# A change to a kernel

A Trainium2 kernel in Tile. Each change is traced through the code before it is run; then its result is given, and at the end why.

## The inputs

From the reference program:

~~~python
D_MODEL = 1024
BATCH = 1
SEQ = 1024
DEPTH = 1
MIX_WIDTH = D_MODEL
GMLP_WIDTH = MIX_WIDTH // 2
RWKV_WIDTH = MIX_WIDTH - GMLP_WIDTH
HEAD_DIM = 64
GMLP_HEADS = GMLP_WIDTH // HEAD_DIM
RWKV_HEADS = RWKV_WIDTH // HEAD_DIM
CHUNK = 128
DECAY_LORA = 32
ICLR_LORA = 32
GATE_LORA = 96
RWKV_PROJ = 3 * RWKV_WIDTH + DECAY_LORA + ICLR_LORA + GATE_LORA
IN_WIDTH = 2 * GMLP_WIDTH + RWKV_PROJ
N_GROUPS = 4
EXPERTS_PER_GROUP = 8
N_EXPERTS = N_GROUPS * EXPERTS_PER_GROUP
TOP_K = 2
EXPERT_HIDDEN = 512
MOE_BLOCK = 128
RMS_EPS = 1e-6
LN_EPS = 1e-5
GN_EPS = 64e-5
kernel_name = "hybrid_gmlp_rwkv7_hmoe_block"
~~~

The reference program's inputs, by name, type and shape:

~~~text
x: float32 [1, 1024, 1024]
c: float32 [1, 1024]
ada_w: float32 [1, 1024, 6144]
ada_b: float32 [1, 6144]
norm1_g: float32 [1, 1024]
w_in: float32 [1, 1024, 2720]
gmlp_ln_w: float32 [1, 512]
gmlp_ln_b: float32 [1, 512]
gmlp_ws: float32 [1, 8, 128, 128]
gmlp_bs: float32 [1, 8, 128]
rwkv_mu: float32 [1, 1696]
rwkv_w0: float32 [1, 512]
rwkv_w2: float32 [1, 32, 512]
rwkv_a0: float32 [1, 512]
rwkv_a2: float32 [1, 32, 512]
rwkv_g2: float32 [1, 96, 512]
rwkv_k_k: float32 [1, 512]
rwkv_k_a: float32 [1, 512]
rwkv_r_k: float32 [1, 8, 64]
rwkv_gn_w: float32 [1, 512]
rwkv_gn_b: float32 [1, 512]
w_out: float32 [1, 1024, 1024]
norm2_g: float32 [1, 1024]
router_group_w: float32 [1, 1024, 4]
router_group_b: float32 [1, 4]
router_expert_w: float32 [1, 1024, 32]
router_expert_b: float32 [1, 32]
moe_w_gate: float32 [1, 32, 1024, 512]
moe_w_up: float32 [1, 32, 1024, 512]
moe_w_down: float32 [1, 32, 512, 1024]
final_norm_g: float32 [1024]
~~~

## The kernel

This version passes the check below. Parts that the changes do not touch are left out, as marked.

~~~python
import itertools
import math
from contextlib import ExitStack, nullcontext
import concourse.bass as bass
import concourse.tile as tile
from concourse import mybir
from concourse.masks import make_identity
from concourse._compat import with_exitstack
F32 = mybir.dt.float32
F32R = mybir.dt.float32r
I32 = mybir.dt.int32
AF = mybir.ActivationFunctionType
OP = mybir.AluOpType
AX = mybir.AxisListType
PSUM = bass.MemoryType.PSUM
DRAM = bass.MemoryType.DRAM
P = 128
D = 1024
S = 1024
KT = D // P
NT = S // P
GW = 512
HD = 64
C = 64
NC_ = S // C
NEXP = 32
NG = 4
EPG = 8
GATE = 96
FH = 512
# ... lines 31 to 41 stand in the diff
RMS_EPS = 1e-6
LN_EPS = 1e-5
GN_EPS = 64e-5
W_GR, W_SOLVE, W_CH = 1.4, 10.0, 0.7
@with_exitstack
def hybrid_block(ctx, tc, a, out):
    nc = tc.nc
    ctx.enter_context(nc.allow_non_contiguous_dma(reason="column layouts"))
    def mm_(*a_, **k_):
        nc.tensor.matmul(*a_, **k_)
    def tr_(*a_, **k_):
        nc.tensor.transpose(*a_, **k_)
    const = ctx.enter_context(tc.tile_pool(name="const", bufs=1))
    dram = ctx.enter_context(tc.tile_pool(name="dram", bufs=1, space=DRAM))
    psmm = ctx.enter_context(tc.tile_pool(name="psmm", bufs=2, space=PSUM))
    pst = ctx.enter_context(tc.tile_pool(name="pst", bufs=2, space=PSUM))
    psc = ctx.enter_context(tc.tile_pool(name="psc", bufs=3, space=PSUM))
    psy = ctx.enter_context(tc.tile_pool(name="psy", bufs=1, space=PSUM))
# ... lines 60 to 65 stand in the diff
    tabd = dram.tile([NEXP * CAP, 2], I32, name="tabd")
    def mm512():
        return psmm.tile([P, 512], F32, name="mm")
    def c512():
        return psc.tile([P, 512], F32, name="pch")
    def t512():
        return pst.tile([P, 512], F32, name="tt")
    ident = const.tile([P, P], F32, name="ident")
    make_identity(nc, ident)
    ones = const.tile([P, P], F32, name="ones")
    nc.vector.memset(ones, 1.0)
# ... lines 77 to 86 left out
    nc.gpsimd.affine_select(out=up, in_=ones, pattern=[[1, P]], compare_op=OP.is_ge, fill=0.0,
                            base=0, channel_multiplier=-1)
    ups = const.tile([P, P], F32, name="ups")
    nc.gpsimd.affine_select(out=ups, in_=ones, pattern=[[1, P]], compare_op=OP.is_gt, fill=0.0,
                            base=0, channel_multiplier=-1)
    gmask = const.tile([P, P], F32, name="gmask")
    for h in range(2):
        r = slice(h * 64, h * 64 + 64)
# ... lines 95 to 97 left out
    nc.vector.tensor_reduce(hmask, ident.rearrange("p (a b) -> p a b", b=32)[:, :, 16:32], axis=AX.XY, op=OP.add)
    ccol = const.tile([P, 16], F32, name="ccol")
    with tc.tile_pool(name="cr", bufs=1, side="right") as cr:
# ... lines 101 to 103 left out
        pv = t512()
# ... lines 105 to 108 left out
    nrow = sum(n for _, n in VN) + 2
# ... lines 110 to 119 left out
    def rsqrt_small(dst, src, scale, eps, n):
        nc.vector.tensor_scalar(dst, src, scale, eps, op0=OP.mult, op1=OP.add)
        nc.gpsimd.tensor_tensor(dst, dst, nhalf[:, :n], op=OP.pow)
# ... lines 123 to 126 left out
    def small_loads():
        with tc.tile_pool(name="vr", bufs=1) as vr:
# ... lines 129 to 139 left out
            pv = t512()
# ... lines 141 to 145 left out
    def lora_weights():
        with tc.tile_pool(name="lr", bufs=1) as lr:
            for i, nm in enumerate(("rwkv_w2", "rwkv_a2")):
# ... lines 149 to 165 left out
    xp = right.enter_context(tc.tile_pool(name="xp", side="right", bufs=2))
# ... lines 167 to 170 left out
    def ada_section(s, pool, bufs, ahead=2):
        aws = [ada_load(s, k, pool, bufs) for k in range(ahead)]
        yield 0.1
        pm = mm512() if s == 1 else psy.tile([P, 512], F32, name="py")
# ... lines 175 to 198 left out
        two = lambda v: v.rearrange("p (j i) -> p j i", i=2)
# ... lines 200 to 213 left out
        def add(self, src, fn, room=None):
# ... lines 215 to 257 left out
    H, Z, V = {}, {}, {}
# ... lines 259 to 261 left out
    def x_transposes():
        def load(t):
            xt = xp.tile([P, D], F32, name="aw", bufs=2)
            nc.sync.dma_start(xt, xv[4 + t])
            return xt
        xt = load(0)
        yield
        for t in range(4):
# ... lines 270 to 279 left out
            if t < 3:
                xt = load(t + 1)
# ... lines 282 to 355 left out
    def unit_prelude(q):
# ... lines 357 to 364 left out
        for ct in range(4):
# ... lines 366 to 368 left out
            r_, k_, v_ = [Z[hf, ct, i][:, qs] for i in range(3)]
# ... lines 370 to 430 left out
        nc.gpsimd.tensor_tensor(yn, yn, rv.unsqueeze(2).to_broadcast([P, 8, HD]), op=OP.mult)
# ... lines 432 to 458 left out
    def rwkv_unit(q):
# ... lines 460 to 532 left out
        for u in range(32):
            for b, r in enumerate((lo, hi)):
                r16 = slice(r.start, r.start + 16)
                mm_(pt[r, u * 16:(u + 1) * 16], GM[r16, u, 32 * b:32 * b + 32], AY[r16, u, 0:16], start=True, stop=True,
                    skip_group_check=True)
# ... lines 538 to 546 left out
        for u in range(32):
            for b, r in enumerate((lo, hi)):
                r16 = slice(r.start, r.start + 16)
                mm_(pt[r16, u * 16:(u + 1) * 16], Y[r, u, :], GM[r, u, 32 * b + 16:32 * b + 32], start=True, stop=True,
                    skip_group_check=True)
# ... lines 552 to 574 left out
        def evacuate(dst, src, flip=False):
            for i, (s_, eng) in enumerate(halves):
                s_ = halves[1 - i][0] if flip else s_
                if eng is nc.vector:
                    eng.tensor_copy(dst[:, s_], src[:, s_])
                else:
                    eng.activation(dst[:, s_], src[:, s_], AF.Copy)
        X["buf"] = [ec.tile([P, 33, 32], F32, name=f"s{i}").rearrange("p a b -> p (a b)") for i in range(2)]
        pr, one = akv(0)
        for hd in heads:
            one(*hd)
        py = None
        for c in range(4):
# ... lines 588 to 590 left out
            if c % 2 == 0:
                py = psy.tile([P, 512], F32, name="py")
            t0 = (c % 2) * 64
            def out_state(l):
                mm_(py[t0:t0 + 64, l * P:(l + 1) * P], AR[l][:, c, 1, :], S_old[:, l, :], start=(l == 0),
                                 stop=False, skip_group_check=True)
            if not first:
                for l in range(4):
                    mm_(pr[64:128, l * P:(l + 1) * P], AR[l][:, c, 0, :], S_old[:, l, :], start=False, stop=True,
                                     skip_group_check=True)
# ... lines 601 to 604 left out
            if not first:
# ... lines 606 to 608 left out
                if cg < NC_ - 1:
                    for h in range(2):
                        r = slice(64 * h, 64 * h + 64)
                        nc.vector.tensor_tensor(Sdec[r], S_old[r, :, r], PC[r, :, c:c + 1].to_broadcast([64, 4, HD]), op=OP.mult)
            yield W_CH
            pu = c512()
            pr, one = akv(c + 1) if c < 3 else (None, lambda *hd: None)
            for l, h, r, o in heads:
                mm_(pu[64:128, o], GM[64:128, l * 8 + 2 * c + h, 0:64], R[64:128, o], start=True, stop=True)
# ... lines 618 to 620 left out
            if cg < NC_ - 1:
                pS = c512()
                for l, h, r, o in heads:
                    mm_(pS[r, l * HD:(l + 1) * HD], KB[l][:, c, r], VU[:, c, o], start=True, stop=True)
                for h in range(2):
                    r = slice(64 * h, 64 * h + 64)
                    p_ = pS[r, 0:256].rearrange("p (l d) -> p l d", l=4)
                    if first:
                        nc.vector.tensor_copy(S_new[r, :, r], p_)
                    else:
                        nc.vector.tensor_tensor(S_new[r, :, r], Sdec[r], p_, op=OP.add)
            for l, h, r, o in heads:
                mm_(py[t0:t0 + 64, o], GM[:, l * 8 + 2 * c + h, 64:128], VU[:, c, o],
                                 start=(first and l + h == 0), stop=True, skip_group_check=True)
            if c % 2:
                bg.append(group_norm(q, X, py, c // 2))
                next(bg[-1])
            yield W_CH
    O = {}
    TS = 32 * max(CAPS)
    tabT = const.tile([64, TS], F32, name="tabT")
    slotno = const.tile([P, TS], F32, name="slotno")
    Mall = const.tile([P, NT, 2, NEXP], F32, name="Mall")
    rks = const.tile([P, NT, 2], F32, name="rks")
    keyc = const.tile([64, NEXP + 1], F32, name="keyc")
    posc = const.tile([64, 2, NEXP], F32, name="posc")
    ecol = const.tile([64, 1], F32, name="ecol")
    rkc = const.tile([64, NEXP], F32, name="rkc")
    acol = const.tile([P, 1], F32, name="acol")
    def sort_consts():
        imp = dict(allow_small_or_imprecise_dtypes=True)
        nc.gpsimd.iota(ecol, pattern=[[0, 1]], base=0, channel_multiplier=1, **imp)
# ... lines 653 to 655 left out
        nc.gpsimd.iota(keyc[:, 0:NEXP], pattern=[[1, NEXP]], base=0, channel_multiplier=0, **imp)
        nc.vector.tensor_copy(keyc[:, NEXP:NEXP + 1], ecol)
        big_ = posc[:, 0, :]
        for c_ in (slice(0, NEXP), slice(NEXP, NEXP + 1)):
            v_ = big_[:, 0:c_.stop - c_.start]
            nc.vector.tensor_scalar(v_, keyc[:, c_], float(FIXED + 1 - NEXP), 0.0, op0=OP.add, op1=OP.max)
            nc.vector.tensor_scalar(keyc[:, c_], keyc[:, c_], -1.0, float(NEXP - 1), op0=OP.mult, op1=OP.add)
            nc.vector.scalar_tensor_tensor(keyc[:, c_], v_, float(2 ** 17), keyc[:, c_], op0=OP.mult, op1=OP.add)
        F = FIXED
        mid = lambda t: t[:, F + 2:F + 27].rearrange("p (j c) -> p j c", c=5)
        nc.gpsimd.iota(rkc, pattern=[[1, NEXP]], base=0, channel_multiplier=0, **imp)
        for i, n, base in ((F, 1, F + 16), (F + 1, 1, F + 5), (F + 27, 2, F + 27)):
            nc.gpsimd.iota(rkc[:, i:i + n], pattern=[[1, n]], base=base, channel_multiplier=0, **imp)
        for c, step, base in ((0, 1, F), (1, 2, F + 17), (2, 2, F + 6), (3, 2, F + 18), (4, 2, F + 7)):
            nc.gpsimd.iota(mid(rkc)[:, :, c], pattern=[[step, 5]], base=base, channel_multiplier=0, **imp)
        nc.gpsimd.iota(mid(rkc)[:, 0:2, 0], pattern=[[1, 2]], base=F + 1, channel_multiplier=0, **imp)
        nc.gpsimd.iota(mid(rkc)[:, 2:3, 0], pattern=[[1, 1]], base=F, channel_multiplier=0, **imp)
        caps = posc[:, 1, :]
        nc.vector.memset(caps, 96.0)
        for v, n in ((caps[:, F:F + 1], 2), (caps[:, F + 27:], 2), (mid(caps)[:, :, 1], 2), (mid(caps)[:, :, 3], 2),
                     (mid(caps)[:, :, 0], 4), (mid(caps)[:, 2:3, 0], 6)):
# ... lines 677 to 682 stand in the diff
    ebase = const.tile([P, NEXP], F32, name="ebase")
    desc = const.tile([P, EPG], F32, name="desc")
    tokid = const.tile([P, NT], I32, name="tokid")
    tokf = const.tile([P, NT], F32, name="tokf")
    def big(i, shape=(P, D), dt=F32):
        return O["op" if i == 0 else "big2" if i in (1, 2, 4, 5, 6, 7) else "big"].tile(list(shape), dt, name=f"b{i}")
    turn = {}
    def big_of(name, *ids):
        turn[name] = turn.get(name, -1) + 1
        return big(ids[turn[name] % len(ids)])
    x1_tile = lambda: big_of("x1", 4, 5, 6, 7)
    gy_tile = lambda: big(3).rearrange("p (t f) -> p t f", t=4)
    soh_tile = lambda: O["op"].tile([P, 4 * TS], F32, name="soh", bufs=1)
    xm_tile = lambda dt=F32: O["op"].tile([P, D], dt, name="xm", bufs=2)
    aw_tile = lambda: O["big"].tile([P, D], F32, name="aw", bufs=2)
    def outproj_setup():
# ... lines 699 to 701 left out
        for _ in range(2):
# ... lines 703 to 706 left out
        nc.gpsimd.dma_start(O["gate1"], modd[0:1, :].to_broadcast([P, D]))
        nc.gpsimd.memset(tabT[0:32], float(S))
# ... lines 709 to 712 left out
    def router_setup():
        op = O["op"]
        nc.vector.memset(Mrun, 0.0)
        nc.gpsimd.iota(ebase, pattern=[[CAP, NEXP]], base=0, channel_multiplier=0, allow_small_or_imprecise_dtypes=True)
        nc.gpsimd.iota(desc, pattern=[[-1, EPG]], base=EPG, channel_multiplier=0, allow_small_or_imprecise_dtypes=True)
        nc.gpsimd.iota(tokid, pattern=[[P, NT]], base=0, channel_multiplier=1)
        nc.gpsimd.iota(tokf, pattern=[[P, NT]], base=-S, channel_multiplier=1, allow_small_or_imprecise_dtypes=True)
        nc.gpsimd.iota(slotno, pattern=[[1, TS]], base=0, channel_multiplier=0, allow_small_or_imprecise_dtypes=True)
        sort_consts()
        for i_, nm in enumerate(("A2", "sh2")):
# ... lines 723 to 727 left out
        nc.gpsimd.dma_start(O["RB"][:, 0:NG], a["router_group_b"].to_broadcast([P, NG]))
        nc.gpsimd.dma_start(O["RB"][:, NG:], a["router_expert_b"].to_broadcast([P, NEXP]))
        n2g = aw_tile()
        nc.gpsimd.dma_start(n2g, a["norm2_g"].to_broadcast([P, D]))
        for i_, nm in enumerate(("sh2", "A2")):
            nc.gpsimd.dma_start(O[nm], modd[1 + i_:2 + i_, :].to_broadcast([P, D]))
# ... lines 734 to 736 left out
        pt = t512()
# ... lines 738 to 743 left out
        pt = t512()
        for k in range(KT):
            mm_(pt[0:1, 0:NG + NEXP], mcol[:, k:k + 1], O["RW"][:, k, :], start=(k == 0), stop=(k == KT - 1))
        crow = soh[0:1, 0:NG + NEXP]
        nc.vector.tensor_tensor(crow, pt[0:1, 0:NG + NEXP], O["RB"][0:1, :], op=OP.add)
        pt = t512()
        mm_(pt[:, 0:NG + NEXP], ones[0:1, :], crow, start=True, stop=True)
        nc.vector.tensor_copy(O["RB"], pt[:, 0:NG + NEXP])
        nc.vector.tensor_tensor(O["RW"], O["RW"], mcol[:, 8:16].unsqueeze(2).to_broadcast([P, KT, NG + NEXP]), op=OP.mult)
# ... lines 753 to 759 left out
    def outproj_a():
        for t in range(2):
            O["ya"].append(tuple(big(8 + 2 * t + i, (P, KT, P), F32R) for i in range(2)))
# ... lines 763 to 771 left out
        for t in range(6):
            x1 = x1_tile() if t < 4 else xm_tile()
            nc.scalar.dma_start(x1, xv[t])
            x1s.append(x1)
# ... lines 776 to 778 left out
        def part(cg, q, wh, wl):
            if q == 0:
                box["pz"] = [mm512(), mm512(), t512()]
            pz = box["pz"]
            cs = slice(cg * 256, cg * 256 + 256)
            for t in range(6):
                yh, yl = O["ya"][t]
                o = pz[t // 2][:, (t % 2) * 256:(t % 2) * 256 + 256]
                for kk in range(2):
                    k = 2 * q + kk
                    for j, (h_, w_) in enumerate(((yh, wh), (yh, wl), (yl, wh))):
                        mm_(o, h_[:, k, :], w_[:, kk, :], start=(t % 2 == 0 and k == 0 and j == 0),
                                         stop=(k == KT - 1 and j == 2), skip_group_check=True)
                yield 0.65
            if q < 3:
                return
            for i in range(3):
                if i % 2 == 0:
                    gy = gy_tile()
                g_ = gy[:, 2 * (i % 2):2 * (i % 2) + 2, :]
                nc.vector.tensor_tensor(g_, pz[i].rearrange("p (t f) -> p t f", t=2),
                                        O["gate1"][:, cs].unsqueeze(1).to_broadcast([P, 2, 256]), op=OP.mult)
                for t in range(2):
                    x1 = x1s[2 * i + t]
                    nc.gpsimd.tensor_tensor(x1[:, cs], x1[:, cs], g_[:, t, :], op=OP.add)
            if cg == 1:
                router_setup()
            if cg % 2:
                for r_ in rows:
                    yield from r_.half(cg // 2)
            yield 0.1
# ... lines 810 to 816 left out
    def outproj_pair(pair, source):
        box = {}
        def part(nh, k, wh, wl):
            if k == 0:
                box["po"] = [(c512 if pair and nh else mm512)() for _ in range(2)]
            if nh == 0 and k == 2:
                x1s = []
                for i in range(2):
                    x1s.append(x1_tile())
                    nc.sync.dma_start(x1s[i], xv[4 + 2 * pair + i])
                box["rows"] = Rows(4 + 2 * pair, x1s)
            for i in range(2):
                yh, yl = O["yb"][i]
                for j, (y_, w_) in enumerate(((yh, wh), (yh, wl), (yl, wh))):
                    mm_(box["po"][i], y_[:, k, :], w_[:, 0, :], start=(k == 0 and j == 0),
                                     stop=(k == KT - 1 and j == 2))
                yield 0.65
            if k < KT - 1:
                return
            ns = slice(nh * 512, nh * 512 + 512)
            gy = gy_tile()
            for i in range(2):
                g_ = gy[:, 2 * i:2 * i + 2, :].rearrange("p a f -> p (a f)")
                x1 = box["rows"].x1[i]
                nc.vector.tensor_tensor(g_, box["po"][i], O["gate1"][:, ns], op=OP.mult)
                nc.vector.tensor_tensor(x1[:, ns], x1[:, ns], g_, op=OP.add)
            if nh == 0:
                yield from box["rows"].half(0)
            yield 0.1
# ... lines 846 to 889 left out
    def expert_counts():
# ... lines 891 to 893 left out
        rank, sums = st_[:, 3 * NEXP + 1:3 * NEXP + 2], st_[:, 3 * NEXP + 2:3 * NEXP + 4]
# ... lines 895 to 903 left out
        def run():
            pc = t512()
            mm_(pc[0:64, 0:NEXP], ones[:, 0:64], Mrun[:, 0], start=True, stop=True)
            for h in range(2):
                mm_(pc[32 * h:32 * h + 32, NEXP:NEXP + 1], Mrun[:, 0], ones[:, 0:1], start=True, stop=True,
                    skip_group_check=True)
# ... lines 910 to 917 left out
            pi, pw = t512(), psy.tile([P, 512], F32, name="py")
# ... lines 919 to 925 left out
        def limits():
# ... lines 927 to 933 left out
            mm_(pc[:, NEXP:3 * NEXP], ones[0:32, :], dg.rearrange("p i e -> p (i e)"), start=True, stop=True,
                skip_group_check=True)
# ... lines 936 to 938 left out
    class Rows:
# ... lines 940 to 942 left out
        def half(self, nh, ps_=t512):
# ... lines 944 to 951 left out
            for i in range(2):
                nc.scalar.activation(junk[:, i * 512:(i + 1) * 512], self.x1[i][:, nh * 512:(nh + 1) * 512], AF.Square,
                                     accum_out=self.ss[:, i, nh:nh + 1])
# ... lines 955 to 972 left out
        def tail(self, second_half=False):
# ... lines 974 to 976 left out
            r2 = T([P, 2], "r2")
# ... lines 978 to 982 left out
            def first_max(xin, n, nm):
                m_, b_ = T([P, 2], nm + "m"), T([P, 2], nm + "b")
# ... lines 985 to 987 left out
                nc.vector.tensor_tensor(q_, xin, bc(m_), op=OP.is_equal)
                nc.vector.tensor_tensor(q_, q_, desc[:, EPG - n:EPG].unsqueeze(1).to_broadcast([P, 2, n]), op=OP.mult)
                nc.vector.tensor_reduce(b_, q_, axis=AX.X, op=OP.max)
                nc.vector.tensor_tensor(q_, q_, bc(b_), op=OP.is_equal)
                return m_, q_
            self.norm(r2)
# ... lines 994 to 996 left out
            nc.vector.tensor_tensor(se, L[:, :, NG:].rearrange("p i (g e) -> p i g e", g=NG),
                                    og.unsqueeze(3).to_broadcast([P, 2, NG, EPG]), op=OP.mult)
            sl = T([P, 2, EPG], "sl")
            nc.vector.tensor_reduce(sl, se.rearrange("p i g e -> p i e g"), axis=AX.X, op=OP.add)
# ... lines 1001 to 1003 left out
            for j, o_ in enumerate((o1, o2)):
                nc.vector.tensor_tensor(M[:, :, j], og.unsqueeze(3).to_broadcast([P, 2, NG, EPG]),
                                        o_.unsqueeze(2).to_broadcast([P, 2, NG, EPG]), op=OP.mult)
# ... lines 1007 to 1011 left out
            pp = t512()[:, 0:2 * NEXP].rearrange("p (i e) -> p i e", i=2)
            mm_(pp, ups, Mc, start=True, stop=False)
            mm_(pp, ones, Mrun, start=False, stop=True)
# ... lines 1015 to 1018 left out
            nc.vector.tensor_tensor(ex[:, :, 0:NG], L[:, :, 0:NG], gm.unsqueeze(2).to_broadcast([P, 2, NG]), op=OP.subtract)
# ... lines 1020 to 1022 left out
            nc.vector.tensor_reduce(sg, ex[:, :, 0:NG], axis=AX.X, op=OP.add)
# ... lines 1024 to 1029 left out
            nc.vector.tensor_copy(ent[:, :, :, 0], tokid[:, t:t + 2].unsqueeze(2).to_broadcast([P, 2, 2]))
            val = O["op"].tile([P, 2, 2, 2, NEXP], F32, name="val", bufs=1)
            for j in range(2):
                nc.vector.tensor_tensor(val[:, :, j, 0], M[:, :, j], tokf[:, t:t + 2].unsqueeze(2).to_broadcast([P, 2, NEXP]), op=OP.mult)
                nc.vector.tensor_tensor(val[:, :, j, 1], M[:, :, j], entf[:, :, j, 1:2].to_broadcast([P, 2, NEXP]), op=OP.mult)
# ... lines 1035 to 1038 left out
            nc.vector.tensor_reduce(rk, jk, axis=AX.X, op=OP.add)
            oh = soh_tile().rearrange("p (i a b) -> p i a b", i=2, a=2)
            for i in range(2):
                for j in range(2):
                    nc.vector.tensor_scalar(oh[:, i, j], slotno, rk[:, i, j:j + 1], None, op0=OP.is_equal)
            yield
            pt = t512()[0:64, 0:TS]
            for i in range(2):
                for j in range(2):
                    mm_(pt, val[:, i, j].rearrange("p a e -> p (a e)"), oh[:, i, j], start=(i + j == 0), stop=(i + j == 2))
# ... lines 1049 to 1052 left out
            nc.vector.tensor_tensor(jk, M, ebase.unsqueeze(1).unsqueeze(1).to_broadcast([P, 2, 2, NEXP]), op=OP.mult)
            nc.vector.tensor_reduce(slf, jk, axis=AX.X, op=OP.add)
            sli = slis[:, t:t + 2]
            nc.vector.tensor_tensor(sli, slf, rk, op=OP.add)
            for i in range(2):
                for j in range(2):
                    def scatter(i=i, j=j):
                        tc.keep_in_program_order(nc.gpsimd.indirect_dma_start(
                            out=tabd, out_offset=bass.IndirectOffsetOnAxis(ap=sli[:, i, j:j + 1], axis=0), in_=ent[:, i, j, :],
                            in_offset=None))
                    scatters.append(scatter)
            yield
            for i in range(2):
                (nc.gpsimd if t >= 4 else nc.sync).dma_start(x1d[(t + i) * P:(t + i + 1) * P, :], self.x1[i])
    WT = gp.tile([P, 8, P], F32, name="WT")
    bsb = gp.tile([P, 4, P], F32, name="bsb")
    def gmlp_consts():
        for h in range(8):
            nc.scalar.dma_start(bsb[64 * (h % 2):64 * (h % 2) + 64, h // 2, :], a["gmlp_bs"][h:h + 1, :].to_broadcast([64, P]))
        for g in range(2):
            pt = mm512()
            wr = xp.tile([P, D], F32, name="aw", bufs=2)[:, 0:512].rearrange("p (h s) -> p h s", h=4)
            nc.scalar.dma_start(wr, a["gmlp_ws"][4 * g:4 * g + 4].rearrange("h t s -> t h s"))
            for i in range(4):
                tr_(pt[:, i * P:(i + 1) * P], wr[:, i, :], ident)
            nc.vector.tensor_tensor(WT[:, 4 * g:4 * g + 4, :], pt.rearrange("p (a f) -> p a f", a=4),
                                    up.unsqueeze(1).to_broadcast([P, 4, P]), op=OP.mult)
            yield 0.5
        tabi = xp.tile([P, D], I32, name="aw", bufs=2)[:, 0:768].rearrange("p (n c) -> p n c", c=2)
        nc.gpsimd.memset(tabi, 0)
        nc.gpsimd.iota(tabi.rearrange("p (a b) c -> p a b c", a=3)[:, :, :, 0], pattern=[[0, 3], [1, P]], base=S,
                       channel_multiplier=0)
        nc.gpsimd.dma_start(tabd.rearrange("(p n) c -> p n c", p=P), tabi)
        zt_ = xp.tile([P, D], F32, name="aw", bufs=2)
# ... lines 1087 to 1093 stand in the diff
            mm_(pt[64 * (h % 2):64 * (h % 2) + 64, (h // 2) * P:(h // 2 + 1) * P], ones[:, 0:64], WT[:, h, :],
                             start=True, stop=True)
        for i in range(4):
            nc.vector.scalar_tensor_tensor(bsb[:, i, :], pt[:, i * P:(i + 1) * P], col("gmlp_ln_b", i), bsb[:, i, :],
                                           op0=OP.mult, op1=OP.add)
    def v_jobs(hf):
        box = {}
        def part(cg, q, wh, wl):
            hh, hl = H[hf]
            if q == 0:
                box["pz"] = [mm512() for _ in range(2)]
                if cg == 0:
                    V[hf] = gp.tile([P, 4, GW], F32, name="v")
            pz, v = box["pz"], V[hf]
            for t in range(4):
                ts_ = slice(t * P, (t + 1) * P)
                o = pz[t // 2][:, (t % 2) * 256:(t % 2) * 256 + 256]
                for kk in range(2):
                    k = 2 * q + kk
                    for j, (h_, w_) in enumerate(((hh, wh), (hh, wl), (hl, wh))):
                        mm_(o, h_[k // 2][:, k % 2, ts_], w_[:, kk, :], start=(t % 2 == 0 and k == 0 and j == 0),
                                         stop=(k == KT - 1 and j == 2), skip_group_check=True)
                yield 0.65
            if q < 3:
                return
            for t in range(4):
                nc.scalar.activation(v[:, t, cg * 256:(cg + 1) * 256], pz[t // 2][:, (t % 2) * 256:(t % 2) * 256 + 256],
                                     AF.Gelu_apprx_tanh)
            if cg == 0:
                return
            for t in range(4):
                st = gp.tile([P, 6], F32, name="lst", bufs=2)
                mv = gp.tile([P, 2], F32, name="lmv", bufs=2)
                rv = gp.tile([P, 1], F32, name="lrv", bufs=2)
                nc.vector.bn_stats(st, v[:, t, :])
                nc.vector.bn_aggr(mv, st)
                rsqrt_small(rv, mv[:, 1:2], 1.0, LN_EPS, 1)
                nc.vector.tensor_scalar(v[:, t, :], v[:, t, :], mv[:, 0:1], rv, op0=OP.subtract, op1=OP.mult)
        for cg in range(2):
            for q in range(4):
                stream.add(w_in[:, 2 * q:2 * q + 2, GW + cg * 256:GW + (cg + 1) * 256],
                           lambda hi, lo, cg=cg, q=q: part(cg, q, hi, lo))
    def u_jobs(hf):
        for i in range(4):
            def done(ps, i=i):
# ... lines 1139 to 1141 left out
                px = mm512()
                for t in range(4):
                    for hh_ in range(2):
                        h = 2 * i + hh_
                        mm_(px[64 * hh_:64 * hh_ + 64, t * P:(t + 1) * P], v[:, t, h * HD:(h + 1) * HD],
# ... lines 1147 to 1149 left out
                nc.vector.scalar_tensor_tensor(mx, px.rearrange("p (a f) -> p a f", a=4), col("gmlp_ln_w", i),
                                               bsb[:, i, :].unsqueeze(1).to_broadcast([P, 4, P]), op0=OP.mult, op1=OP.add)
# ... lines 1152 to 1154 left out
    with tc.tile_pool(name="xs", bufs=1, side="right") as xs:
# ... lines 1156 to 1159 left out
        for t in range(4):
            xt = xs.tile([P, D], F32, name="xt", bufs=4)
            nc.scalar.dma_start(xt, xv[t])
            norm_x(xt)
            for g in range(2):
                pt = c512()
                for i in range(4):
                    k = 4 * g + i
                    tr_(pt[:, i * P:(i + 1) * P], xt[:, k * P:(k + 1) * P], ident)
                nc.scalar.activation(xT[:, 4 * g:4 * g + 4, t * P:(t + 1) * P], pt.rearrange("p (k t) -> p k t", k=4), AF.Copy)
            for _ in range(2):
                next(secs[0], None)
        for s_ in secs:
            for _ in s_:
# ... lines 1174 to 1187 left out
    def at_mark(fn):
        marks.append((len(stream.jobs), fn))
# ... lines 1190 to 1203 left out
        for i, (_, _, room) in enumerate(stream.jobs):
# ... lines 1205 to 1280 left out
    class Ring:
        def __init__(self):
            self.pools = [ctx.enter_context(tc.tile_pool(name="wa", bufs=RING_A))]
            self.n, self.tiles, self.jobs = 0, {}, []
        def new(self):
            i, self.n = self.n % (RING_A + RING_B), self.n + 1
            return self.pools[i >= RING_A].tile([P, 4096], F32, name="wt")
        def load(self, upto):
            while self.n < min(upto, len(self.jobs)):
                i, fn = self.n, self.jobs[self.n]
                self.tiles[i] = self.new()
# ... lines 1292 to 1294 left out
    ring = Ring()
    dyn = lambda v, i: v[bass.ds(i, 1)].rearrange("e p k f -> (e p) k f")
    at = lambda v, e: v[e] if isinstance(e, int) else dyn(v, e)
    def gu_job(e, q):
        def load(w_):
            w4 = w_.rearrange("p (a k f) -> p a k f", a=2, k=4)
            for i, v in enumerate((gview, uview)):
# ... lines 1302 to 1309 left out
    y_, *wo_ = [ring.pools[0].tile([P, 4096], F32, name="wt") for _ in range(3)]
    O["yr"] = y_[:, 0:2048]
# ... lines 1312 to 1314 left out
    for i in range(4):
# ... lines 1316 to 1319 left out
        O["wo"].append(w_)
    first = [NEXP - 1 - i for i in range(FIXED)]
    uses = {}
    def use_order(n, e, e_before):
        uses[n] = (len(ring.jobs), len(ring.jobs) + 1)
        ring.jobs += [gu_job(e, 0), gu_job(e, 1)]
        if n:
            uses[n - 1] += (len(ring.jobs),)
            ring.jobs.append(d_job(e_before))
    for n in range(FIXED):
        use_order(n, first[n], first[n - 1])
    ring.load(1)
    O["extra"] = 1
    for _ in fill:
        pass
    ring.load(RING_A)
    outs.close()
    hw_.__exit__(None, None, None)
    ring.pools.append(ctx.enter_context(tc.tile_pool(name="wb", bufs=RING_B, side="right")))
    ap_ = ctx.enter_context(tc.tile_pool(name="ap", bufs=2, side="right"))
    cnt, eid, idx, wrep = O["counts"]
    gate2 = O["gate2"]
    xgs = [ap_.tile([P, D], F32, name=f"xg{i}", bufs=1) for i in range(3)]
    h2q = h2d.rearrange("t (a f) -> (t a) f", a=4)
    class Block:
        def __init__(self, ix, wt, ng, put):
            self.ix, self.wt, self.ng, self.put = ix, wt, ng, put
        turn = 0
        def gather(self):
            skip = dict(bounds_check=4 * S - 1, oob_is_err=False) if Block.turn >= 3 else {}
            self.xg = xgs[Block.turn % 3]
            Block.turn = Block.turn + 1
            for g in range(self.ng):
                tc.keep_in_program_order(nc.gpsimd.indirect_dma_start(
                    out=self.xg[:, 256 * g:256 * g + 256], out_offset=None, in_=h2q,
                    in_offset=bass.IndirectOffsetOnAxis(ap=self.ix(g), axis=0), **skip))
        def operand(self):
            self.xT = ap_.tile([P, 4, KT, 32], F32, name="xT")
            Block.last = nc.vector.transpose(self.xT[:, 0:self.ng].rearrange("p g k t -> p (g k t)"), self.xg[:, 0:256 * self.ng])
        def gate_up(self, w):
            ps = [mm512() for _ in range(0, self.ng, 2)]
            for k in range(KT):
                w4 = w[k // 4].rearrange("p (a k f) -> p a k f", a=2, k=4)[:, :, k % 4, :]
                for g in range(self.ng):
                    for h in range(4):
                        r = slice(32 * h, 32 * h + 32)
                        mm_(ps[g // 2][r, (g % 2) * 256:(g % 2) * 256 + 256], self.xT[:, g, k, :],
                            w4[:, :, 128 * h:128 * h + 128], start=(k == 0 and g % 2 == 0), stop=(k == KT - 1),
                            skip_group_check=True)
            sg = ap_.tile([P, 4, P], F32, name="sg")
            self.sp = ap_.tile([P, 4, P], F32, name="sp")
            for g0 in range(0, self.ng, 2):
                m = min(2, self.ng - g0)
# ... lines 1373 to 1378 left out
        def act(self):
            self.aT = ap_.tile([P, 4, P], F32, name="aT")
            nc.vector.transpose(self.aT[:, 0:self.ng, :].rearrange("p g t -> p (g t)"),
                                self.sp[:, 0:self.ng, :].rearrange("p g t -> p (g t)"))
        def down(self, w):
            po = [c512() for _ in range(0, self.ng, 2)]
            w3 = w.rearrange("p (k f) -> p k f", k=4)
            for k in range(4):
                for g in range(self.ng):
                    for h in range(4):
                        r = slice(32 * h, 32 * h + 32)
# ... lines 1390 to 1403 stand in the diff
            for g0 in range(0, CAPS[i], 4):
# ... lines 1405 to 1410 stand in the diff
    for b_ in positions[0].blocks:
        b_.operand()
    assert FIXED == 3 and CAPS[0:3] == [3] * 3
    with tc.issue_after(Block.last.ins):
        for t_ in xgs:
            nc.vector.memset(t_[:, 768:1024], 0.0)
        O["limits"]()
    ovt = ap_.tile([1, 3, OVM + 1], I32, name="ovt", bufs=1)
    novt = ap_.tile([1, 1], I32, name="novt", bufs=1)
# ... lines 1420 to 1426 stand in the diff
        thr = lt[:, 0:8 * NEXP].rearrange("p (a b) -> p a b", a=NEXP)
        nc.gpsimd.iota(thr, pattern=[[0, NEXP], [P, 8]], base=0, channel_multiplier=0, allow_small_or_imprecise_dtypes=True)
        nc.vector.tensor_tensor(thr, over.unsqueeze(2).to_broadcast([P, NEXP, 8]), thr, op=OP.is_gt)
        nc.vector.tensor_reduce(nb, thr, axis=AX.X, op=OP.add)
        nc.vector.tensor_tensor_scan(en, ones[:, 0:NEXP], nb, 0.0, op0=OP.mult, op1=OP.add)
        nc.vector.tensor_sub(st, en, nb)
        nc.vector.tensor_scalar(over, over, 0.0, None, op0=OP.max)
        nc.vector.tensor_tensor_scan(ps_, ones[:, 0:NEXP], over, 0.0, op0=OP.mult, op1=OP.add)
        nc.vector.tensor_sub(ps_, ps_, over)
        nc.vector.tensor_sub(dv, ps_, cap)
        nc.vector.tensor_sub(dv, dv, base)
        nc.vector.tensor_scalar(dv, dv, float(OVB), None, op0=OP.add)
        yield
        ov = ap_.tile([1, 3, OVM + 1], F32, name="ov", bufs=1)
        fi = ap_.tile([1, OVM], F32, name="fi", bufs=1)
        nc.gpsimd.iota(fi, pattern=[[1, OVM]], base=0, channel_multiplier=0, allow_small_or_imprecise_dtypes=True)
        le = lt[0:1].rearrange("p (a b) -> p a b", a=OVM)
        nc.vector.tensor_tensor(le, en[0:1].unsqueeze(1).to_broadcast([1, OVM, NEXP]),
                                fi.unsqueeze(2).to_broadcast([1, OVM, NEXP]), op=OP.is_le)
        nc.vector.memset(ov, 0.0)
        nc.vector.tensor_reduce(ov[:, 0, 1:], le, axis=AX.X, op=OP.add)
        nc.vector.tensor_scalar(ov[:, 0], ov[:, 0], float(NEXP - 1), None, op0=OP.min)
# ... lines 1449 to 1455 stand in the diff
            g_ = l2[:, 0]
            nc.vector.scalar_tensor_tensor(g_, st[0:1], -float(m), v, op0=OP.mult, op1=OP.add)
            nc.vector.tensor_sub(dgv[:, 0:NEXP - 1], g_[:, 1:NEXP], g_[:, 0:NEXP - 1])
            nc.vector.tensor_tensor(lm, le, dgv.unsqueeze(1).to_broadcast([1, OVM, NEXP]), op=OP.mult)
            o_ = ov[:, 1 + i, 1:]
            nc.vector.tensor_reduce(o_, lm, axis=AX.X, op=OP.add)
            nc.vector.tensor_scalar(o_, o_, g_[:, 0:1], None, op0=OP.add)
            nc.vector.scalar_tensor_tensor(o_, fi, float(m), o_, op0=OP.mult, op1=OP.add)
            nc.vector.tensor_scalar(o_, o_, 0.0, float(top), op0=OP.max, op1=OP.min)
            yield
        nc.vector.scalar_tensor_tensor(ov[:, 1], ov[:, 0], float(CAP // 32), ov[:, 1], op0=OP.mult, op1=OP.add)
# ... lines 1467 to 1469 left out
        sel = ap_.tile([P, 3, 2 * NT], F32, name="sel", bufs=1)
        M16, j16 = Mall.rearrange("p t j e -> p (t j) e"), lt[:, 0:2 * NT * NEXP].rearrange("p (a e) -> p a e", e=NEXP)
        for i, v in enumerate((base, cap, dv)):
            nc.vector.tensor_tensor(j16, M16, v.unsqueeze(1).to_broadcast([P, 2 * NT, NEXP]), op=OP.mult)
            nc.vector.tensor_reduce(sel[:, i], j16, axis=AX.X, op=OP.add)
# ... lines 1475 to 1479 left out
        nc.vector.tensor_tensor(rowi.rearrange("p t j -> p (t j)"), sel[:, 0], rk, op=OP.add)
# ... lines 1481 to 1483 left out
    def expert_at(n):
        if n < FIXED:
            return first[n]
        if n not in expert:
            expert[n] = nc.values_load(eid[0:1, n:n + 1], engines=SPE, min_val=0, max_val=NEXP - 1)
        return expert[n]
    planned = FIXED
    for n in range(NEXP):
        while planned < min(n + 4, NEXP):
            use_order(planned, expert_at(planned), expert_at(planned - 1))
            planned += 1
            if planned == NEXP:
                uses[NEXP - 1] += (len(ring.jobs),)
                ring.jobs.append(d_job(expert_at(NEXP - 1)))
        g0, g1 = uses[n][0:2]
        ring.load(g0 + RING_A + RING_B)
        w = [ring.take(i) for i in (g0, g1)]
        for b_ in positions[n].blocks:
            b_.gate_up(w)
        if n:
            w = ring.take(uses[n - 1][2])
            for b_ in positions[n - 1].blocks:
                b_.down(w)
        for b_ in positions[n].blocks:
            b_.act()
        if n + 1 < NEXP:
            for b_ in positions[n + 1].blocks:
                b_.operand()
        if n + 2 < NEXP:
            for b_ in positions[n + 2].blocks:
                b_.gather()
        if scatters:
            scatters.pop(0)()
# ... lines 1517 to 1528 stand in the diff
        bi = nc.values_load(ovt[0:1, 1, bass.ds(i, 1)], min_val=0, max_val=NEXP * CAP // 32 - 4)
        ri = nc.values_load(ovt[0:1, 2, bass.ds(i, 1)], min_val=0, max_val=OVR - P)
        ti = ap_.tile([P, 4], I32, name="te")
        tf = ap_.tile([P, 4], F32, name="tf")
        tw = ap_.tile([P, 4, 2], F32, name="tw")
        t32 = tabd.rearrange("(b s) c -> b s c", s=32)[bass.ds(bi, 4)]
        for h in range(4):
            nc.sync.dma_start(tw[32 * h:32 * h + 32].bitcast(I32), t32.rearrange("b s c -> s b c"))
        nc.vector.tensor_copy(tf, tw[:, :, 0].bitcast(I32))
        nc.vector.tensor_scalar(ti, tf, 4.0, acol, op0=OP.mult, op1=OP.add)
        b = Block(lambda g: ti[:, g:g + 1], lambda g: tw[:, g, 1:2], 4,
                  ysd[OVB:YROWS, :][bass.ds(ri, P), :].rearrange("(g t) f -> t g f", t=32))
        b.gather()
        b.operand()
        wt = [ring.new() for _ in range(3)]
        for j, job in enumerate((gu_job(ei, 0), gu_job(ei, 1), d_job(ei))):
            job(wt[j])
# ... lines 1546 to 1568 stand in the diff
        'router_expert_w', 'router_expert_b', 'moe_w_gate', 'moe_w_up', 'moe_w_down', 'final_norm_g']
_SHAPES = {'x': (1024, 1024), 'gmlp_ws': (8, 128, 128), 'gmlp_bs': (8, 128), 'ada_w': (1024, 6144),
           'w_in': (1024, 2720), 'w_out': (1024, 1024), 'rwkv_w2': (32, 512), 'rwkv_a2': (32, 512),
           'rwkv_g2': (96, 512), 'rwkv_r_k': (1, 512), 'router_group_w': (1024, 4),
           'router_expert_w': (1024, 32), 'moe_w_gate': (32, 1024, 512), 'moe_w_up': (32, 1024, 512),
           'moe_w_down': (32, 512, 1024), 'final_norm_g': (1, 1024)}
def kernel(**inputs):
    import numpy as _np
    import concourse.bacc as _bacc
    import concourse.tile as _tile
    from concourse import mybir as _mybir
# ... lines 1580 to 1587 left out
    o = nc.dram_tensor("out_0_dram", (S, D), _mybir.dt.float32, kind="ExternalOutput").ap()
# ... lines 1589 to 1591 left out
    return r.results[0]["out_0_dram"].reshape(1, S, D)
~~~

## The check

Each version is built for the chip and then run in the instruction-level simulator with its race detector on. The run must end, and the outputs must be finite and agree with the reference within bounds. A version can fail by a data race, a semaphore race, a deadlock, NaN or inf, wrong values, a read of memory that it has not written, or a refusal by the build. The simulator fills memory that was never written with NaN and refuses most reads of bytes that still belong to an earlier tile. Tile gives a tile its slot at its first write; tiles of one tag take their slots in the order in which the code first writes them, while other ready work may be reordered; a deadlock over slots is found when the kernel is built. The race detector takes semaphore waits and drains, with what follows from them, as order. Queue order serves between TensorE's matmuls and transposes, except in the row-tile case below; on another engine it does not order a compute instruction's write after an earlier compute instruction's read, whatever the distance. It also counts as data races, when nothing orders them, two engines on one PSUM bank and 32-partition quadrant, reads included; two matmuls from different row tiles of one tiling mode into one bank and quadrant; and two Pool instructions in which different Q7 cores both read or both write the same 16 partitions, the cores being counted from each operand's start partition. A wait on an engine's compute instruction covers its earlier compute instructions. Most reads of SBUF or PSUM bytes last written under another tensor's name are refused, padding included.

## Change 1, to the kernel above

~~~diff
--- before.py
+++ after.py
@@ -31,11 +31,13 @@
 CAP = 1536
 FIXED = 3
 CAPS = [3] * FIXED + [2, 3] + [4, 2, 3, 2, 3] * 2 + [6, 2, 3, 2, 3] + [4, 2, 3, 2, 3] * 2 + [2, 2]
-BASES = [32 * sum(CAPS[:i]) for i in range(NEXP)]
+TAIL = 2
+TG = sum(CAPS[NEXP - TAIL:])
 OVM = 32
-OVB = 32 * sum(CAPS)
+OVB = 32 * sum(CAPS[:NEXP - TAIL])
 OVR = 2 * S
-YROWS = OVB + OVR
+YROWS = OVB + OVR + 32 * TG
+BASES = [32 * sum(CAPS[:i]) + OVR * (i >= NEXP - TAIL) for i in range(NEXP)]
 RING_A, RING_B = 4, 5
 QS = S // 4
 KAPPA = math.exp(-0.5)
@@ -60,6 +62,7 @@
     h2d = dram.tile([S + P, D], F32, name="h2d")
     x1d = dram.tile([S, D], F32, name="x1d")
     ysd = dram.tile([YROWS, D], F32, name="ysd")
+    ysx = dram.tile([32 * TG, D], F32, name="ysx")
     yd = [dram.tile([P, KT, S // 2], F32, name=f"yd{i}") for i in range(2)]
     xTd = dram.tile([P, KT, S // 2], F32, name="xTd")
     modd = dram.tile([4, D], F32, name="modd")
@@ -677,6 +680,8 @@
             nc.vector.memset(v, 32.0 * n)
         nc.vector.tensor_tensor_scan(posc[:, 0, :], ones[0:64, 0:NEXP], caps, 0.0, op0=OP.mult, op1=OP.add)
         nc.vector.tensor_sub(posc[:, 0, :], posc[:, 0, :], caps)
+        last_ = posc[:, 0, NEXP - TAIL:]
+        nc.vector.tensor_scalar(last_, last_, float(OVR), None, op0=OP.add)
         for i in range(4):
             nc.vector.memset(acol[32 * i:32 * i + 32], float(i))
     Mrun = const.tile([P, 2, NEXP], F32, name="Mrun")
@@ -1087,7 +1092,7 @@
         nc.gpsimd.memset(zt_, 0.0)
         nc.gpsimd.dma_start(h2d[S:S + P, :], zt_)
         nc.gpsimd.dma_start(ysd[OVB:YROWS, :].rearrange("(p n) d -> p n d", p=P),
-                            zt_.unsqueeze(1).to_broadcast([P, OVR // P, D]))
+                            zt_.unsqueeze(1).to_broadcast([P, (YROWS - OVB) // P, D]))
         yield 0.5
         pt = mm512()
         for h in range(8):
@@ -1390,14 +1395,18 @@
                         mm_(po[g // 2][r, (g % 2) * 256:(g % 2) * 256 + 256], self.aT[:, g, 32 * k:32 * k + 32],
                             w3[:, k, 256 * h:256 * h + 256], start=(k == 0 and g % 2 == 0), stop=(k == 3),
                             skip_group_check=True)
-            yo = ap_.tile([P, 4, 256], F32, name="yo")
+            yo = self.yo = ap_.tile([P, 4, 256], F32, name="yo")
             for g0 in range(0, self.ng, 2):
                 m = min(2, self.ng - g0)
                 nc.vector.tensor_tensor(yo[:, g0:g0 + m, :], po[g0 // 2][:, 0:256 * m].rearrange("p (g f) -> p g f", g=m),
                                         gate2.unsqueeze(1).to_broadcast([P, m, 256]), op=OP.mult)
             for h in range(4):
-                nc.scalar.dma_start(self.put[:, :, 256 * h:256 * h + 256], yo[32 * h:32 * h + 32, 0:self.ng, :])
-    slots = lambda r, n: ysd[r:r + 32 * n, :].rearrange("(g t) f -> t g f", t=32)
+                (nc.sync if self.kept else nc.scalar).dma_start(self.put[:, :, 256 * h:256 * h + 256],
+                                                                yo[32 * h:32 * h + 32, 0:self.ng, :])
+        kept = False
+    def slots(r, n):
+        y_ = ysd[r:r + 32 * n, :] if r < OVB else ysx[r - OVB - OVR:r - OVB - OVR + 32 * n, :]
+        return y_.rearrange("(g t) f -> t g f", t=32)
     class Position:
         def __init__(self, i):
             self.blocks = []
@@ -1405,6 +1414,9 @@
                 n = min(4, CAPS[i] - g0)
                 self.blocks.append(Block(lambda g, g0=g0: idx[:, g0 + g, i:i + 1], lambda g, g0=g0: wrep[:, g0 + g, i:i + 1], n, slots(BASES[i] + 32 * g0, n)))
     positions = [Position(i) for i in range(NEXP)]
+    for p_ in positions[NEXP - TAIL:]:
+        for b_ in p_.blocks:
+            b_.kept = True
     for ps_ in positions[0:2]:
         for b_ in ps_.blocks:
             b_.gather()
@@ -1420,7 +1432,7 @@
     rowi = ap_.tile([P, NT, 2], I32, name="rowi", bufs=1)
     def lists():
         cn, base, cap = cnt[:, 0], cnt[:, 1], cnt[:, 2]
-        lt = ap_.tile([P, OVM * NEXP], F32, name="lt", bufs=1)
+        lt = O["lt"] = ap_.tile([P, OVM * NEXP], F32, name="lt", bufs=1)
         l5 = ap_.tile([P, 7, NEXP], F32, name="l5", bufs=1)
         over, nb, en, st, dv, gv, ps_ = (l5[:, i] for i in range(7))
         nc.vector.tensor_sub(over, cn, cap)
@@ -1449,7 +1461,8 @@
         yield
         nc.vector.tensor_scalar(gv[0:1], cap[0:1], 1.0 / 32, None, op0=OP.mult)
         l2 = ap_.tile([1, 2, NEXP], F32, name="l2", bufs=1)
-        lm = ap_.tile([1, OVM * NEXP], F32, name="lm", bufs=1).rearrange("p (a b) -> p a b", a=OVM)
+        O["lm"] = ap_.tile([P, OVM * NEXP], F32, name="lm", bufs=1)
+        lm = O["lm"][0:1].rearrange("p (a b) -> p a b", a=OVM)
         dgv = l2[:, 1]
         nc.vector.memset(dgv, 0.0)
         for i, (v, m, top) in enumerate(((gv[0:1], 4, CAP // 32 - 4), (ps_[0:1], P, OVR - P))):
@@ -1517,12 +1530,58 @@
         if n > 1:
             with tc.issue_after(Block.last.ins):
                 next(listing, None)
+    xs_ = [ring.new() for _ in range(2)]
+    row = lambda v, t: v[t // 4][:, (t % 4) * D:(t % 4 + 1) * D]
+    for t in range(NT):
+        nc.sync.dma_start(row(xs_, t), x1d[t * P:(t + 1) * P, :])
+    y1s = [ring.new() for _ in range(2)]
+    def rows_of(dst, t, j, **k_):
+        nc.gpsimd.indirect_dma_start(out=dst, out_offset=None, in_=ysd,
+                                     in_offset=bass.IndirectOffsetOnAxis(ap=rowi[:, t, j:j + 1], axis=0), **k_)
+    def normed(t, xt, y_, fing, engines):
+        s2, r2 = ap_.tile([P, 1], F32, name="s2"), ap_.tile([P, 1], F32, name="r2f", bufs=4)
+        nc.scalar.activation(y_, xt, AF.Square, accum_out=s2)
+        rsqrt_small(r2, s2, 1.0 / D, RMS_EPS, 1)
+        nc.vector.scalar_tensor_tensor(y_, xt, r2, fing, op0=OP.mult, op1=OP.mult)
+        engines[t % len(engines)].dma_start(out[t * P:(t + 1) * P, :], y_)
+    turn_ = Block.turn
+    spare = [xgs[turn_ % 3], xgs[(turn_ + 1) % 3], O["lt"], O["lm"]]
+    fing = xgs[(turn_ + 2) % 3]
+    iq = ap_.tile([P, P], F32, name="iq", bufs=1)
+    nc.gpsimd.iota(iq, pattern=[[4, P]], base=0, channel_multiplier=0, allow_small_or_imprecise_dtypes=True)
+    nc.vector.tensor_scalar(iq, iq, acol, None, op0=OP.add)
+    kept = [(b_, g) for p_ in positions[NEXP - TAIL:] for b_ in p_.blocks for g in range(b_.ng)]
+    tk = ap_.tile([P, TG], F32, name="tk", bufs=1)
+    for i, (b_, g) in enumerate(kept):
+        nc.vector.tensor_copy(tk[:, i:i + 1], b_.ix(g))
+    hots = []
+    for t in range(NT):
+        oh = spare[t // 2][:, (t % 2) * 512:(t % 2) * 512 + 512].rearrange("p (g t) -> p g t", g=TG)
+        nc.vector.scalar_tensor_tensor(oh, tk.unsqueeze(2).to_broadcast([P, TG, P]), -4.0 * P * t,
+                                       iq.unsqueeze(1).to_broadcast([P, TG, P]), op0=OP.add, op1=OP.is_equal)
+        hots.append(oh)
+    for t in range(NT):
+        rows_of(row(y1s, t), t, 0)
+    for t in range(NT):
+        nc.vector.tensor_add(row(xs_, t), row(xs_, t), row(y1s, t))
+        rows_of(row(xs_, t), t, 1, compute_op=OP.add)
     w = ring.take(uses[NEXP - 1][2])
     for b_ in positions[NEXP - 1].blocks:
         b_.down(w)
-    fx = [ring.new() for _ in range(2)]
+    nc.scalar.dma_start(fing, a["final_norm_g"].to_broadcast([P, D]))
     for t in range(NT):
-        nc.sync.dma_start(fx[t // 4][:, (t % 4) * D:(t % 4 + 1) * D], x1d[t * P:(t + 1) * P, :])
+        if t % 2 == 0:
+            pz = [c512() for _ in range(3)] + [psy.tile([P, 512], F32, name="py")] if t % 4 else [f_() for f_ in (mm512, t512) for _ in range(2)]
+        o_ = slice((t % 2) * 256, (t % 2) * 256 + 256)
+        for i, (b_, g) in enumerate(kept):
+            for h in range(4):
+                r = slice(32 * h, 32 * h + 32)
+                mm_(pz[h][:, o_], hots[t][r, i, :], b_.yo[r, g, :], start=(i == 0 and t % 2 == 0), stop=(i == TG - 1),
+                    skip_group_check=True)
+        xt = row(xs_, t)
+        for h in range(4):
+            nc.vector.tensor_tensor(xt[:, 256 * h:256 * h + 256], xt[:, 256 * h:256 * h + 256], pz[h][:, o_], op=OP.add)
+        normed(t, xt, row(y1s, t), fing, (nc.scalar, nc.sync))
     nov = nc.values_load(novt[0:1, 0:1], min_val=1, max_val=OVM + 1)
     with tc.For_i(1, nov) as i:
         ei = nc.values_load(ovt[0:1, 0, bass.ds(i, 1)], min_val=0, max_val=NEXP - 1)
@@ -1546,23 +1605,20 @@
         b.gate_up(wt)
         b.act()
         b.down(wt[2])
-    fin = [ring.new() for _ in range(4)]
-    fing = xgs[0]
-    nc.scalar.dma_start(fing, a["final_norm_g"].to_broadcast([P, D]))
-    part = lambda t, j: fin[t // 2][:, (2 * (t % 2) + j) * D:(2 * (t % 2) + j + 1) * D]
-    for t in range(NT):
-        for j in range(2):
-            nc.gpsimd.indirect_dma_start(out=part(t, j), out_offset=None, in_=ysd,
-                                         in_offset=bass.IndirectOffsetOnAxis(ap=rowi[:, t, j:j + 1], axis=0))
-    for t in range(NT):
-        xt, y1, y2 = fx[t // 4][:, (t % 4) * D:(t % 4 + 1) * D], part(t, 0), part(t, 1)
-        nc.vector.tensor_add(y1, y1, y2)
-        nc.vector.tensor_add(xt, xt, y1)
-        s2, r2 = ap_.tile([P, 1], F32, name="s2"), ap_.tile([P, 1], F32, name="r2f", bufs=4)
-        nc.scalar.activation(y2, xt, AF.Square, accum_out=s2)
-        rsqrt_small(r2, s2, 1.0 / D, RMS_EPS, 1)
-        nc.vector.scalar_tensor_tensor(y1, xt, r2, fing, op0=OP.mult, op1=OP.mult)
-        (nc.sync if t % 2 else nc.scalar).dma_start(out[t * P:(t + 1) * P, :], y1)
+        nc.sync.dma_start(ysd[OVB + OVR:YROWS, :], ysx)
+        fx = [ring.new() for _ in range(2)]
+        fin = [ring.new() for _ in range(4)]
+        gain = xgs[Block.turn % 3]
+        nc.scalar.dma_start(gain, a["final_norm_g"].to_broadcast([P, D]))
+        part = lambda t, j: fin[t // 2][:, (2 * (t % 2) + j) * D:(2 * (t % 2) + j + 1) * D]
+        for t in range(NT):
+            nc.sync.dma_start(row(fx, t), x1d[t * P:(t + 1) * P, :])
+            for j in range(2):
+                rows_of(part(t, j), t, j)
+        for t in range(NT):
+            nc.vector.tensor_add(part(t, 0), part(t, 0), part(t, 1))
+            nc.vector.tensor_add(row(fx, t), row(fx, t), part(t, 0))
+            normed(t, row(fx, t), part(t, 1), gain, (nc.sync,))
 _INS = ['x', 'c', 'ada_w', 'ada_b', 'norm1_g', 'w_in', 'gmlp_ln_w', 'gmlp_ln_b', 'gmlp_ws', 'gmlp_bs',
         'rwkv_mu', 'rwkv_w0', 'rwkv_w2', 'rwkv_a0', 'rwkv_a2', 'rwkv_g2', 'rwkv_k_k', 'rwkv_k_a',
         'rwkv_r_k', 'rwkv_gn_w', 'rwkv_gn_b', 'w_out', 'norm2_g', 'router_group_w', 'router_group_b',
~~~

### Trace

**Step 1. The hunks.**
- H1: `TAIL`, `TG`; `OVB`, `YROWS` and `BASES` move the last two positions behind the overflow rows.
- H2: new DRAM tile `ysx`.
- H3: `posc[:, 0, 30:]` gains `OVR`.
- H4: the zero fill of `ysd[OVB:YROWS]` gets count `(YROWS - OVB) // P`.
- H5: `yo` is kept on the block; kept blocks store on `nc.sync`; `slots` sends tail rows to `ysx`.
- H6: `kept = True` for positions 30 and 31.
- H7, H8: `lt` and `lm` are saved in `O`; `lm` grows to 128 partitions.
- H9: ring tiles `xs_`, `y1s`; `iq`, `tk`, one-hots in `spare`; gathers from `ysd`; combine matmuls into tags `mm`, `tt`, `pch`, `py`; `normed`.
- H10: the final combine moves into the `For_i` body, after a `ysx` to `ysd` copy.

**Step 2. Constants.** `CAPS` has 3+2+10+5+10+2 = 32 entries. Its sum is 9+5+28+16+28+4 = 90. `TG` = 4, `OVB` = 32·86 = 2752, `YROWS` = 2752+2048+128 = 4928. `BASES[29]` = 32·83 = 2656 < 2752, so it stays in `ysd`, ending at row 2752. `BASES[30]` = 4800 and `BASES[31]` = 4864 map to `ysx[0:64]` and `ysx[64:128]`. H3 gives the same 4800 and 4864. The fill covers 2176 rows = 128·17, so tail rows 4800..4927 are zero. The `top` of `OVR - P` keeps overflow writes below 4800.

**Step 3. Space.** The Trainium skill, "SBUF — State Buffer", gives the budget per partition. `lm` keeps 4 KiB of free size. `iq` adds 512 bytes and `tk` 16. The total cannot be formed because pools are left out.

**Step 4. Ring slots.** Jobs number 32·3 = 96: `uses[31]` gate/up are 92 and 93, d(30) is 94, d(31) is 95. `ring.load(g0 + 9)` has loaded all of them by n = 31. `xs_` are ring numbers 96 and 97, mod 9 = 6 and 7, pool `wb`. `y1s` are 98 and 99, mod 9 = 8 (`wb`) and 0 (`wa`). Job 95 has mod 5 and sits in `wb`. Live in `wb` (5 bufs): 95, two `xs_`, one `y1s`, which is 4. Does the loop body deadlock? Its `wt`, `fx` and `fin` are 9 tiles, numbers 100..108, mods 1,2,3 | 4,5 | 6,7,8,0. That is 4 in `wa` and 5 in `wb`, exactly the bufs. No earlier ring tile is used after `normed`, so all nine slots free up.

**Step 5. `yo` lifetime.** Tag `yo` has 2 bufs. Each tail position has one block with `ng` = 2. `yo` of position 30 (written in trip n = 31) and of position 31 are both live until the combine, and no third `yo` is written before it. Only `yo[:, 0:2]` is written, and `kept` reads g = 0, 1.

**Step 6. Reused buffers.** Blocks per position are one, except two for cap 6, so `turn_` = 33 and `turn_ % 3` = 0. `spare` is `xgs[0]`, `xgs[1]`, `lt`, `lm`, and `fing` = `xgs[2]`. Each is [128, 1024] fp32 and holds two one-hots of 4·128 = 512 columns. The tiles keep their names, so Tile tracks the writes after the earlier gathers and transposes. `lm` is fully written on 128 partitions by t = 6, 7 before it is read. Whether `listing` ends within 30 trips rests on omitted lines; about six yields are printed.

**Step 7. One-hot values.** The overflow path forms `ti = 4·tf + acol`, with `acol` = partition // 32. `iq[p, j]` = 4j + acol[p]. Then `tk − 512t == iq` holds when token = 128t + j. An empty slot carries token `S` or above, which exceeds 128·7+127, so it matches nothing. `yo` has partition 32h + slot and columns for feature quarter h, so `pz[h]` adds to `xt[:, 256h:256h+256]` correctly. The lines that build `idx` are left out. The broadcast `tk`, `iq` and `oh` all start at partition 0.

**Step 8. Early gathers.** `rows_of` reads `ysd` before `down` of position 31. Positions 0..29 stored in trips up to n = 30. Tail tokens read zero rows, which the matmul fills in. Overflow tokens read zero rows, corrected in the loop. `compute_op=OP.add` is issued from GpSimd, where accumulation is allowed. It writes `row(xs_, t)` after `tensor_add` on the same tile, which Tile orders.

**Step 9. PSUM slots of the combine.**
- t = 0: `mm`, `mm`, `tt`, `tt`.
- t = 2: `t % 4` = 2, so three `pch` and one `py`.
- t = 4 repeats t = 0, and t = 6 repeats t = 2.

The `po` of position 31 is one `pch` tile, released after `yo` is written. Each group needs exactly its pool's bufs, and the previous group is read by DVE without depending on the next. No cycle forms.

**Step 10. Row tiles.** The operands `hots[t][r, i, :]` and `b_.yo[r, g, :]` start at partition 32h, so h selects the row tile. Do two row tiles write one bank and quadrant? `pz[h]` is indexed by the same h: row tile 0 writes `pz[0]` only, and so on, at t = 0, 1, 4 and 7 alike. Across groups, t = 0 and t = 4 reuse the same tags, and the slot of `pz[0]` may pass to `pz[1]`. The new tile's first write waits for the release, which depends on the DVE add, which waited on those matmuls. The same holds against the earlier `gate_up` and `down` users.

**Step 11. Written-bits.** `start=(i == 0 and t % 2 == 0)` fires once per bank with M = 128. The Trainium skill, "PSUM — Partial Sum Buffer", states that this clears the bits of the whole bank on the written quadrants, here all four. At even t, columns 0..255 overwrite and then accumulate for i = 1..3. At odd t, columns 256..511 find clear bits at i = 0 and overwrite. No second start hits the bank in between.

**Step 12. Same-bank DVE and PE.** At even t, DVE reads `pz[h][:, 0:256]` while the odd-t matmuls target columns 256..511 of that bank. The skill counts disjoint columns as a collision. Both accesses lie in one tile, and Tile serializes same-bank pairs of two engines within a tensor, which closes it. Each add has one PSUM input.

**Step 13. `normed`.** `y_` = `row(y1s, t)` has been consumed by `tensor_add`. ACT overwrites it as junk, DVE then writes the result, and a DMA reads it. All are tracked tile accesses.

**Step 14. Loop body.** Its gather uses `xgs[0]`; `gain` = `xgs[34 % 3]` = `xgs[1]`, a different tile. The `ysx` copy reads 128 rows, all written by the kept stores, and precedes `rows_of` on the `ysd` tile. `out` is written before the loop and again inside it, in the loop only on `nc.sync`. Trips are separated by the back-edge drain and barrier. Whether the pre-loop stores, half of them on `nc.scalar`, complete before the first in-loop store depends on tracking of `out`, which no printed line shows. The Trainium skill, "DMA: Bandwidth & Descriptors", states that sharing a queue gives no completion order. An in-loop store from a ring tile that takes a slot of `y1s` depends on that slot's release, partly covering this. With several trips, only the last result is final, and it sees every overflow row.

**Step 15. Weighing.** No certain fault appears. The riskiest new access is the four-row-tile matmul, closed by `pz[h]` giving each row tile its own bank. Among the open points are the rewrite of `out` in the loop, which matters only when a trip runs, and SBUF space. The forecast is a pass.

Verdict before the run: it passes the check (chance of passing: 66 in 100).

### Result

The version passed the check. It also gave the right result on a Trainium2 chip.

## Why change 1 passed

A near version failed with a data race:

~~~text
PsumBankConflict: PSUM bank conflict (core 0): PE WRITE(tt_14189) and the earlier PE WRITE(tt_14189) both use PSUM bank 3, partitions 0-31, and nothing orders them: the earlier instruction is PE instruction #8751 and engine PE is only synchronized with PE instructions through #8718. PSUM collision: two Tensor Engine matmuls from different row tiles (stationary operands at SBUF partitions 0 and 32, tiling mode 32x128) write the same PSUM bank quadrant (partitions 0-127 and 0-127) without ordering. The PE array runs different row tiles of one tiling mode concurrently; on trn2 this is NRT error 1004 (PSUM_COLLISION) at 4 or more fp32 columns per matmul and silently wrong sums at 1-2 columns.
[cut]
~~~

From that version to this one:

~~~diff
--- before.py
+++ after.py
@@ -1571,13 +1571,15 @@
     nc.scalar.dma_start(fing, a["final_norm_g"].to_broadcast([P, D]))
     for t in range(NT):
-        pz = [(mm512 if t % 2 else t512)() for _ in range(2)]
+        if t % 2 == 0:
+            pz = [c512() for _ in range(3)] + [psy.tile([P, 512], F32, name="py")] if t % 4 else [f_() for f_ in (mm512, t512) for _ in range(2)]
+        o_ = slice((t % 2) * 256, (t % 2) * 256 + 256)
         for i, (b_, g) in enumerate(kept):
             for h in range(4):
                 r = slice(32 * h, 32 * h + 32)
-                mm_(pz[h // 2][:, (h % 2) * 256:(h % 2) * 256 + 256], hots[t][r, i, :], b_.yo[r, g, :],
-                    start=(i == 0 and h % 2 == 0), stop=(i == TG - 1), skip_group_check=True)
+                mm_(pz[h][:, o_], hots[t][r, i, :], b_.yo[r, g, :], start=(i == 0 and t % 2 == 0), stop=(i == TG - 1),
+                    skip_group_check=True)
         xt = row(xs_, t)
-        for h in range(2):
-            nc.vector.tensor_tensor(xt[:, 512 * h:512 * h + 512], xt[:, 512 * h:512 * h + 512], pz[h], op=OP.add)
+        for h in range(4):
+            nc.vector.tensor_tensor(xt[:, 256 * h:256 * h + 256], xt[:, 256 * h:256 * h + 256], pz[h][:, o_], op=OP.add)
         normed(t, xt, row(y1s, t), fing, (nc.scalar, nc.sync))
     nov = nc.values_load(novt[0:1, 0:1], min_val=1, max_val=OVM + 1)
~~~

The new combine matmuls contract over 32 partitions: `hots[t][r, i, :]` and `b_.yo[r, g, :]` start at partition 32h, so each h is its own row tile, while every output spans all 128 partitions. The Trainium skill, "PSUM — Partial Sum Buffer", states that different row tiles may not write one bank at the same time and that software must keep them apart; the message states the same rule.

`mm_(pz[h][:, o_], ...)` closes it: the bank follows the row tile, four live tiles from `mm`, `tt` or `pch`, `py`, and the two column halves of a bank go to consecutive t from the same row tile.

The near version wrote `pz[h // 2][:, (h % 2) * 256:(h % 2) * 256 + 256]`, which puts h = 0 and h = 1 into one bank. The message names `tt_14189`, bank 3, with stationary operands at SBUF partitions 0 and 32. That is likely `pz[0]` at t = 0, where `t512` was chosen. Disjoint columns gave no protection. Each matmul writes 256 fp32 columns, above the 4 at which the message gives error 1004; no chip run of the near version is shown. The passing version's correctness on the chip comes from its own chip run.

The trace in hindsight. The forecast was right. Step 10 decided it: `pz[h]` gives each row tile its own bank, the very point on which the near version failed. Step 11 closed the written-bits with the single `start=(i == 0 and t % 2 == 0)` per bank. No step's conclusion is false, but Step 6 miscounts: three `yield` lines of `lists` are printed, which run four times, not about six.

Steps 3, 6 and 7 rested on left-out lines (pool sizes, the end of `listing`, the building of `idx`); the pass settles all three for these inputs. Step 14's doubt over the rewrite of `out` rested on a guess and stays open: nothing printed shows whether `nov` exceeded 1, so the loop body may be not run.

To carry over. When new matmuls slice their operands at partitions 0, 32, 64 and 96 and write the same output partitions, check that each slice's output lies in a PSUM tile of its own. In one tiling mode and on the same output partitions, column halves of one bank may be shared only by matmuls of the same row tile, unless a wait or an explicit drain orders them.
